# A change to a kernel

A Trainium2 kernel in raw Bass. Each change is traced through the code before it is run; then its result is given, and at the end why.

## The inputs

From the reference program:

~~~python
D_MODEL = 1024
BATCH = 1
SEQ = 512
DEPTH = 2
CTX_LEN = 256
GRID_W = 64
Q_BLOCK = 128
ROPE_THETA = 10000.0
EPS = 1e-6
F_GROUPS = 4
F_GROUP_DIM = 128
F_WIDTH = F_GROUPS * F_GROUP_DIM
MLA_HEADS = 8
MLA_Q_RANK = 256
MLA_KV_RANK = 256
MLA_NOPE_DIM = 64
MLA_ROPE_DIM = 32
MLA_QK_DIM = MLA_NOPE_DIM + MLA_ROPE_DIM
MLA_V_DIM = 64
MLA_WIDTH = MLA_HEADS * MLA_V_DIM
GQA_HEADS = 8
GQA_KV_HEADS = 2
GQA_GROUP = GQA_HEADS // GQA_KV_HEADS
GQA_HEAD_DIM = 64
GQA_WIDTH = GQA_HEADS * GQA_HEAD_DIM
GQA_KV_WIDTH = GQA_KV_HEADS * GQA_HEAD_DIM
N_BRANCHES = 3
D_FF = 4 * D_MODEL
N_MOD = 6
KV_COLS = MLA_KV_RANK + MLA_ROPE_DIM + 2 * GQA_KV_WIDTH
KV_SPLITS = (MLA_KV_RANK, MLA_KV_RANK + MLA_ROPE_DIM, MLA_KV_RANK + MLA_ROPE_DIM + GQA_KV_WIDTH)
REST_SPLITS = (F_WIDTH, F_WIDTH + MLA_Q_RANK, F_WIDTH + MLA_Q_RANK + GQA_WIDTH)
IN_COLS = KV_COLS + F_WIDTH + MLA_Q_RANK + GQA_WIDTH + N_BRANCHES * D_MODEL
HEAD_DIM = 64
N_A_LAYERS = DEPTH // 2
MEM_HEADS = 4
def setup_inputs(seed=0):
    out = dict(first_inputs(seed))
    for name, value in second_inputs(seed + 1).items():
        if name != "x":
            out[name + "_2"] = value
    return out
def setup_inputs(seed=0):
    import zlib
    import numpy as np
    out = dict(_drawn_inputs(seed))
    spreads = {}
    factors = {'ctx': 7.273,
     'b_ada': 4.072,
     'b_gate': 8.0,
     'mla_q_g': 8.0,
     'mla_kv_g': 8.0,
     'w_uq': 6.29,
     'w_uk': 6.879,
     'gqa_q_g': 8.0,
     'gqa_k_g': 8.0,
     'a_norm_2': 3.991,
     'a_q_norm_2': 8.0,
     'a_k_norm_2': 7.757,
     'a_lambda_q1_2': 3.689,
     'a_subln_2': 7.095,
     'kv_norm_2': 8.0,
     'b_norm_2': 8.0,
     'mem_norm_2': 8.0,
     'mem_q_norm_2': 8.0,
     'mem_k_norm_2': 8.0}
    for name, (base, spread) in spreads.items():
        noise = np.random.default_rng([zlib.crc32(name.encode()), seed]).standard_normal(out[name].shape)
        drawn = base * np.exp(spread * noise) if base else spread * noise
        out[name] = __import__('jax').numpy.asarray(drawn.astype(out[name].dtype))
    for name, factor in factors.items():
        out[name] = (out[name] * factor).astype(out[name].dtype)
    return out
~~~

## The kernel

This version passes the check below. Parts that the changes do not touch are left out, as marked.

~~~python
from collections import namedtuple
from contextlib import ExitStack, contextmanager
import itertools
from math import sqrt
import numpy as np
import concourse.bass as bass
from concourse import mybir
F32 = mybir.dt.float32
F32R = mybir.dt.float32r
I32 = mybir.dt.int32
ALU = mybir.AluOpType
ACT = mybir.ActivationFunctionType
AX_X = mybir.AxisListType.X
ds = bass.ds
P = 128
D = 1024
KD = D // P
S, M = 512, 256
T = S + M
XT, CT, NT = S // P, M // P, T // P
DEPTH = 2
# ... lines 22 to 34 left out
ALPHA = (2.0 * DEPTH) ** 0.25
# ... lines 36 to 52 left out
        self.sem, self.n = sem, 0
class Chain:
    def __init__(self, sem):
        self.sem, self.base, self.k = sem, 0, 0
    def link(self, eng, ins):
        self.k += 1
        ins.then_inc(self.sem, 1)
        eng.wait_ge(self.sem, self.base + self.k)
# ... lines 61 to 78 left out
def build(nc, A, out):
    ctx = ExitStack()
    with ctx:
# ... lines 82 to 89 left out
        def signal(name):
            return Signal(ctx.enter_context(nc.semaphore(name)))
# ... lines 92 to 99 left out
        U = placed("U", 34128)
        ident = sb("ident", P)
        rope = sb("rope", XT, 96)
        modc = sb("modc", DEPTH, 6 * KD, 2)
# ... lines 104 to 133 left out
        ps = ctx.enter_context(nc.psum_tensor("ps", [P, 8, 512], F32))
        x_d = nc.dram_tensor("x_scratch", (P, XT, D), F32).ap()
        hi_d = nc.dram_tensor("hi_scratch", (P, KD, T), F32).ap()
        mod_d = nc.dram_tensor("mod_scratch", (DEPTH, 2, 6 * D), F32).ap()
# ... lines 138 to 140 left out
        mm_done = signal("mm_done")
        evac_done = signal("evac_done")
# ... lines 143 to 151 left out
        root_ready = signal("root_ready")
        turn_done = signal("turn_done")
        turn_taken = signal("turn_taken")
        hi_ready = signal("hi_ready")
        ht_ready = signal("ht_ready")
        hi_stored = signal("hi_stored")
        dft_loaded = signal("dft_loaded")
        hi_back = signal("hi_back")
        scales_ready = signal("scales_ready")
        wo_loaded = signal("wo_loaded")
        g_loaded = signal("g_loaded")
        gb_loaded = signal("gb_loaded")
        gb_scaled = signal("gb_scaled")
        x_loaded = signal("x_loaded")
        ctx_loaded = signal("ctx_loaded")
        c_loaded = signal("c_loaded")
        bias_loaded = signal("bias_loaded")
        sil_ready = signal("sil_ready")
        bias_turned = signal("bias_turned")
        mod_turned = signal("mod_turned")
        mod_ready = signal("mod_ready")
        x_stored = signal("x_stored")
        x_back = signal("x_back")
        st_ready = signal("st_ready")
        p_ready = signal("p_ready")
        p_rounded = signal("p_rounded")
        p_split = signal("p_split")
        pv_done = signal("pv_done")
        m_ready = signal("m_ready")
        m_taken = signal("m_taken")
        n_ready = signal("n_ready")
        n_taken = signal("n_taken")
        row_loaded = signal("row_loaded")
        j_ready = signal("j_ready")
        j_rounded = signal("j_rounded")
        j_split = signal("j_split")
        v_rounded = signal("v_rounded")
        v_split = signal("v_split")
# ... lines 190 to 203 left out
        credited = [mm_done, evac_done, act_done, dve_done, xn_ready, scores_ready, o_done]
        dve_chain = Chain(ctx.enter_context(nc.semaphore("dve_chain")))
# ... lines 206 to 219 left out
        def split_operand(src, hi, lo, n):
            with block() as b:
                @b.scalar
                def _(act):
                    for k in range(KD):
                        act.activation(hi[:, k, 0:n], src[:, k, 0:n], ACT.Copy).then_inc(act_done.sem, 1)
                @b.vector
                def _(dve):
                    for k in range(KD):
                        dve.wait_ge(act_done.sem, act_done.n + k + 1)
                        last = dve.tensor_tensor(lo[:, k, 0:n], src[:, k, 0:n], hi[:, k, 0:n].bitcast(F32), ALU.subtract)
                    dve_chain.link(dve, last)
# ... lines 232 to 237 left out
        def first_loads(sp, wait):
            if at_stream[0] < len(streams):
                _, _, issue = streams[at_stream[0]]
                for s in range(SLOTS):
                    wait(s)
                    for d in issue(sp, s, s):
                        d.then_inc(ring_full[s].sem, 16)
        def gemm(G, mms, evac, depth, split=None, join=True, ready=None, loads=None, macs=None, behind=None, between=None):
            n, parts, issue = streams[at_stream[0]]
            at_stream[0] += 1
            with block(join) as b:
                @b.sync
                def _(sp):
                    for i in range(n // 2 - 1):
                        for s in range(SLOTS):
                            if macs:
                                macs.sp(sp, i * 2 + s)
                            sp.wait_ge(mm_done.sem, i * (2 * G) + mm_done.n + (s + 1) * G)
                            for d in issue(sp, s, i * 2 + s + 2):
                                d.then_inc(ring_full[s].sem, 16)
                    def free(s):
                        if macs:
                            macs.sp(sp, n - 2 + s)
                        sp.wait_ge(mm_done.sem, mm_done.n + (n - 1 + s) * G)
                    if loads:
                        loads(sp, free)
                    else:
                        first_loads(sp, free)
                @b.tensor
                def _(pe):
                    def body(i):
                        for s in range(SLOTS):
                            pe.wait_ge(ring_full[s].sem, i * (16 * parts) + ring_full[s].n + 16 * parts)
                            for g in range(G):
# ... lines 272 to 289 left out
                                last.then_inc(mm_done.sem, 1)
# ... lines 291 to 324 left out
                        b.vector(splitter)
                    else:
                        b.gpsimd(splitter)
                    for s in range(SLOTS):
                        w_rounded[s].n += pieces * n // 2
                        w_split[s].n += pieces * n // 2
            for s in range(SLOTS):
                ring_full[s].n += 16 * parts * (n // 2)
            mm_done.n += n * G
            evac_done.n += n * G
        def loop(n, body):
            for i in range(n // 2):
                body(i)
        MODROW = U[0:2, 6 * D:8 * D]
        BIAS = view(8 * D, DEPTH, P)
        sil = stat[:, 16:32].rearrange("p (k c) -> p k c", c=2)
        def start():
# ... lines 342 to 353 stand in the diff
                def _(act):
                    cc = stat[:, 0:16].rearrange("p (k c) -> p k c", c=2)
# ... lines 356 to 361 stand in the diff
                def _(pool):
                    for sg in credited:
                        pool.sem_inc(sg.sem, CREDIT)
                @b.vector
                def _(dve):
                    dve.memset(cst[:, 0:1], EPS)
                    dve.memset(cst[:, 1:2], 1.0)
                    for i in range(2):
                        for j in range(2):
                            dve.memset(pick[:, i, j:j + 1], 1.0 if i == j else 0.0)
# ... lines 372 to 378 stand in the diff
                    pe.wait_ge(bias_loaded.sem, 48)
                    for l in range(DEPTH):
                        last = pe.transpose(ps[:, 7, l * 6 * KD:(l + 1) * 6 * KD], BIAS[0:6 * KD, l, :],
                                            ident[0:6 * KD, 0:6 * KD])
                    last.then_inc(bias_turned.sem, 1)
                    pe.wait_ge(sil_ready.sem, 1)
                @b.vector
                def _(dve):
                    dve.wait_ge(bias_turned.sem, 1)
                    turned = ps[:, 7, 0:DEPTH * 6 * KD].rearrange("p (l j) -> p l j", l=DEPTH)
                    for c in range(2):
                        for part in range(6):
                            js = slice(part * KD, (part + 1) * KD)
                            last = dve.tensor_scalar(modc[:, :, js, c], turned[:, :, js], float(part % 3 == 1), None, ALU.add)
                    dve_chain.link(dve, last)
# ... lines 394 to 404 stand in the diff
                def _(pe):
                    pe.wait_ge(evac_done.sem, evac_done.n)
                    for j in range(2 * KD):
                        t = pe.transpose(ps[:, 7, 2 * j:2 * j + 2], MODROW[:, j * P:(j + 1) * P], ident[0:2, 0:2])
                    t.then_inc(mod_turned.sem, 1)
                @b.vector
                def _(dve):
                    dve.wait_ge(mod_turned.sem, 1)
                    m = modc[:, 0, 0:2 * KD, :]
                    dve.tensor_tensor(m, m, ps[:, 7, 0:4 * KD].rearrange("p (a b) -> p a b", b=2),
                                      ALU.add).then_inc(mod_ready.sem, 1)
        MAC_W = [view(30144 + i * 1024, 2, 512) for i in range(2)]
        MAC_ACC = view(32192, 2, 512)
        MAC_ROW = view(33216, 512)
        class Macs:
            done = 0
            def __init__(self, units, conds, bank, first=0):
                self.units, self.conds, self.bank, self.first = units, conds, bank, first
                self.base = Macs.done
                Macs.done += len(units)
                self.rows = {u: sum(p % 3 == 2 for _, p, _ in units[:u]) for u in range(len(units) + 1)}
                self.row_base = mac_stored.n // 16
# ... lines 427 to 436 left out
            def sp(self, sp, slot_index):
# ... lines 438 to 446 left out
                if u is not None:
                    l, part, half = self.units[u]
                    if part % 3 == 2:
                        col = part * D + half * 512
                        sp.wait_ge(mac_stored.sem, 16 * (self.row_base + self.rows[u]))
                        for r in range(2):
                            sp.dma_start(MAC_ROW[r:r + 1, :], A["b_ada"][l:l + 1, col:col + 512]).then_inc(mac_bias.sem, 16)
# ... lines 454 to 518 left out
                def _(sp):
                    with nc.allow_non_contiguous_dma("columns of small parameters"):
                        for part in range(2):
                            sp.dma_start(bgate[:, part, :], A["b_gate"][l].rearrange("(j p) -> p j", p=P)).then_inc(loaded.sem, 16)
                        sp.dma_start(gcol[:, 0:2], A["mla_kv_g"][l].rearrange("(j p) -> p j", p=P)).then_inc(loaded.sem, 16)
                        sp.dma_start(gcol[:, 2:4], A["mla_q_g"][l].rearrange("(j p) -> p j", p=P)).then_inc(loaded.sem, 16)
                    sp.dma_start(grow[:, 0, :], A["gqa_q_g"][l].partition_broadcast(P)).then_inc(loaded.sem, 16)
                    sp.dma_start(grow[:, 1, :], A["gqa_k_g"][l].partition_broadcast(P)).then_inc(loaded.sem, 16)
                    sp.wait_ge(loaded.sem, loaded.n + 96)
# ... lines 528 to 545 left out
        Pass = namedtuple("Pass", "xn turned taken hi ht var root")
# ... lines 547 to 553 left out
        def spread(dve, p, t, eps, j, square=False):
# ... lines 555 to 562 left out
            dve.wait_ge(root_ready.sem, p.root + j + 1)
# ... lines 564 to 567 left out
        def root(act, p, t, j):
            act.wait_ge(var_ready.sem, p.var + j + 1)
            act.activation(ROOT[:, t:t + 1], RSTD[:, t:t + 1], ACT.Sqrt).then_inc(root_ready.sem, 1)
# ... lines 571 to 574 left out
        def turn_tile(pe, p, n, xn, bank):
            pe.wait_ge(xn_ready.sem, p.xn + n + 1)
            if n >= 2:
                pe.wait_ge(turn_taken.sem, p.taken + n - 1)
            for k in range(KD):
                last = pe.transpose(ps[:, bank + k // 4, k % 4 * P:(k % 4 + 1) * P], xn[:, k * P:(k + 1) * P], ident[:, :])
            last.then_inc(turn_done.sem, 1)
        def place_tile(act, p, l, part, t, bank):
# ... lines 583 to 591 left out
            act.activation(HT_HI[:, :, tokens], HT[:, :, tokens], ACT.Copy).then_inc(hi_ready.sem, 1)
        def gain_tile(act, p, n, t, bank):
# ... lines 594 to 600 left out
            act.activation(HT_HI[:, :, tokens], HT[:, :, tokens], ACT.Copy).then_inc(hi_ready.sem, 1)
        def rest_tile(pool, p, t, n=None):
            tokens = slice(t * P, (t + 1) * P)
            pool.wait_ge(hi_ready.sem, p.hi + (t if n is None else n) + 1)
            pool.tensor_tensor(HT_LO[:, :, tokens], HT[:, :, tokens], HT_HI[:, :, tokens].bitcast(F32),
                               ALU.subtract).then_inc(ht_ready.sem, 1)
        def store_hi(sp, p):
            sp.wait_ge(hi_ready.sem, p.hi + NT)
            sp.dma_start(hi_d, HT_HI[:, :, :].bitcast(F32)).then_inc(hi_stored.sem, 16)
        XNS = view(0, NT, D)
        def first_ht():
            p = tile_pass(NT, NT)
            with block(False) as b:
                @b.vector
                def _(dve):
                    for t in range(NT):
                        if t == 0:
                            dve.wait_ge(x_loaded.sem, 16)
                        if t == XT:
                            dve.wait_ge(ctx_loaded.sem, 16)
# ... lines 621 to 631 stand in the diff
                def _(sp):
# ... lines 633 to 639 stand in the diff
                    act.wait_ge(mod_ready.sem, 1)
                    for t in range(NT):
                        place_tile(act, p, 0, 0, t, 2 * (t % 2))
                @b.gpsimd
                def _(pool):
                    for t in range(NT):
                        rest_tile(pool, p, t)
            loaded.n += 96
            hi_stored.n += 16
            return p
        HT_HI = rounded_view("ht_hi", "U", at_ot, KD, T)
        PROJECT_W = [rounded_view(f"project_w_hi{s}", "U", at_xn + D + s * KD * 320, KD * 320) for s in range(SLOTS)]
        def project(nt, width, col, dst, join=True, ready=None, macs=None):
            def mms(s, g, d):
                tokens = slice(g * P, (g + 1) * P)
                return [(4 + d, width, [p for k in range(KD) for p in parts(HT_HI[:, k, tokens], HT_LO[:, k, tokens],
                                                                           *weight_parts(s, PROJECT_W, width, k, 0, width))])]
            def evac(b, n):
                @b.scalar
                def _(act):
                    def body(i):
                        for s in range(2):
                            for g in range(nt):
                                d = s * nt + g
                                act.wait_ge(mm_done.sem, i * (2 * nt) + mm_done.n + d + 1)
                                act.activation(dst[:, g, ds(i * (2 * width) + col + s * width, width)],
                                               ps[:, 4 + d % 4, 0:width], ACT.Copy).then_inc(evac_done.sem, 1)
                    loop(n, body)
# ... lines 668 to 674 left out
        def fourier_loads(now):
            sp = nc.sync
            sp.wait_ge(xn_ready.sem, now.xn + NT)
# ... lines 678 to 681 left out
        def fourier(nt):
# ... lines 683 to 688 left out
            with block() as b:
                @b.sync
                def _(sp):
                    sp.wait_ge(hi_stored.sem, hi_stored.n)
                @b.tensor
                def _(pe):
                    def sums(i):
                        t0, n, toks, step, f = groups[i]
                        for trig in range(2):
# ... lines 698 to 704 left out
                            last.then_inc(mm_done.sem, 1)
                    def transform(i):
# ... lines 707 to 711 left out
                        last.then_inc(mm_done.sem, 1)
# ... lines 713 to 721 left out
                def _(act):
                    def sums(i):
                        t0, n, toks, step, f = groups[i]
                        half = toks // 2
                        for trig in range(2):
                            src, to = ps[:, 2 * (i % 2) + trig], AB[i % 2][:, trig]
                            act.wait_ge(mm_done.sem, mm_done.n + sums_at(i, trig))
                            act.activation(to[:, 0:half + 1], src[:, 0:half + 1], ACT.Copy, scale=sqrt(step))
                            act.activation(to[:, half + 1:toks], src[:, half - 1:0:-1], ACT.Copy,
                                           scale=(1 - 2 * trig) * sqrt(step)).then_inc(evac_done.sem, 1)
                    def transform(i):
                        t0, n, toks, step, f = groups[i]
                        act.wait_ge(mm_done.sem, mm_done.n + transform_at(i))
                        act.activation(FT[:, f, t0 * P:t0 * P + toks], ps[:, 4 + i % 2, 0:toks],
                                       ACT.Copy).then_inc(evac_done.sem, 1)
# ... lines 737 to 746 left out
            mm_done.n += 3 * N
# ... lines 748 to 819 left out
        def transposes(jobs, stores=()):
            with block() as b:
                @b.tensor
                def _(pe):
                    for n, (srcs, evs) in enumerate(jobs):
                        pe.wait_ge(evac_done.sem, evac_done.n + n - 3)
                        for i, src in enumerate(srcs):
                            w = src.shape[1]
                            last = pe.transpose(ps[0:w, 2 * (n % 4) + i // 4, (i % 4) * P:(i % 4 + 1) * P], src,
                                                ident[:, :])
                        last.then_inc(mm_done.sem, 1)
                @b.scalar
                def _(act):
                    for n, (srcs, evs) in enumerate(jobs):
                        act.wait_ge(mm_done.sem, mm_done.n + n + 1)
                        if before := sum(a < n and a % 2 == n % 2 for a, _, _ in stores):
                            act.wait_ge(tile_stored[n % 2].sem, tile_stored[n % 2].n + 16 * before)
                        for dst, (r0, r1), (c0, c1), gain in evs:
                            src = ps[r0:r1, 2 * (n % 4):2 * (n % 4) + 2, :].rearrange("p a b -> p (a b)")[:, c0:c1]
                            last = (act.activation(dst, src, ACT.Copy) if gain is None
                                    else act.activation(dst, src, ACT.Copy, scale=gain) if isinstance(gain, float)
# ... lines 841 to 843 left out
                def _(sp):
                    for after, dram, sbuf in stores:
                        sp.wait_ge(evac_done.sem, evac_done.n + after + 1)
                        sp.dma_start(dram, sbuf).then_inc(tile_stored[after % 2].sem, 16)
                    if stores:
                        for i in range(2):
                            sp.wait_ge(tile_stored[i].sem, tile_stored[i].n + 16 * sum(a % 2 == i for a, _, _ in stores))
            mm_done.n += len(jobs)
# ... lines 852 to 865 left out
        def up(nt, nq):
# ... lines 867 to 877 left out
            with block(False) as b:
                @b.tensor
                def _(pe):
                    for s in range(2):
                        pe.wait_ge(ring_full[s].sem, ring_full[s].n + 16 * parts)
                    for g, (pairs, cols, _, _) in enumerate(groups):
                        pe.wait_ge(evac_done.sem, evac_done.n + g - 7)
                        for k, (lhsT, rhs) in enumerate(pairs):
                            last = pe.matmul(ps[:, g % 8, 0:cols], lhsT, rhs, start=(k == 0), stop=(k == 1))
                        last.then_inc(mm_done.sem, 1)
                @b.scalar
                def _(act):
                    for g, (pairs, cols, dst, gain) in enumerate(groups):
                        act.wait_ge(mm_done.sem, mm_done.n + g + 1)
                        src = ps[:, g % 8, 0:cols]
                        if len(dst.shape) == 3:
                            src = src.rearrange("p (h d) -> p h d", d=NOPE)
                        (act.activation(dst, src, ACT.Copy) if gain is None else
                         act.activation(dst, src, ACT.Copy, scale=gain)).then_inc(evac_done.sem, 1)
                @b.sync
                def _(sp):
                    sp.wait_ge(mm_done.sem, mm_done.n + len(groups))
                    for d in streams[at_stream[0]][2](sp, 0, 0):
                        d.then_inc(ring_full[0].sem, 16)
# ... lines 902 to 919 left out
                def _(pool):
                    kr = P1[:, 0:nt, KR_COL:KR_COL + ROT]
                    for h in range(H):
                        last = pool.tensor_copy(KF[:, 0:nt, h, NOPE:QK], kr)
                    last.then_inc(ones_ready.sem, 1)
# ... lines 925 to 928 left out
            mm_done.n += len(groups)
# ... lines 930 to 953 left out
        def attend(l, nq):
# ... lines 955 to 1005 left out
            v_mm, v_evac = mm_done.n, evac_done.n
# ... lines 1007 to 1009 left out
            with block(False) as b:
                @b.sync
                def _(sp):
                    for h in range(HEADS):
                        past(sp, n_taken, nt_0, h + 1)
                        sp.dma_start(row(h)[:, 0:nq * P].rearrange("a (t q) -> a t q", q=P).bitcast(F32),
                                     NMT[0:nq, :].bitcast(F32)).then_inc(row_loaded.sem, 16)
                        if H < h <= H + 4:
                            past(sp, pv_done, pv_0, H * UH)
                            hi_again(sp, 2 * (h - H - 1))
                @b.tensor
                def _(pe):
                    def piece(h, i):
                        n = piece_at[h] + i
                        past(pe, j_split, js_0, n)
                        for what, tiles, at in piece_parts(h, i):
                            for t in tiles:
                                src = q_cols(h, t) if what == "q" else k_cols(h, t)
                                c = at + t % XT * P
                                last = pe.transpose(ps[0:QK if mla(h) else HD, 4, c:c + P], src, ident[:, :])
# ... lines 1030 to 1047 left out
                    def maxima_turned(h):
                        past(pe, m_taken, mt_0, (h + 1) * MM)
                        pe.transpose(ps[0:nq, 0, 0:P], NM[:, h % 2, 0:nq], ident[:, :]).then_inc(n_ready.sem, 1)
# ... lines 1051 to 1087 left out
                    def up_values(t):
# ... lines 1089 to 1092 left out
                        last.then_inc(mm_done.sem, 1)
# ... lines 1094 to 1112 left out
                def _(act):
                    def piece(h, i):
# ... lines 1115 to 1117 left out
                        for what, tiles, at in piece_parts(h, i):
# ... lines 1119 to 1121 left out
                            last = act.activation(dst[0:w, c0:c1], src, ACT.Copy)
                            if not mla(h):
                                again = KL[kbuf(h)][0:HD] if what == "k" else QH[h % HB][HD:P]
                                last = act.activation(again[:, c0:c1], src, ACT.Copy)
                        last.then_inc(j_rounded.sem, 1)
                    def exponentials(g):
# ... lines 1128 to 1135 left out
                        act.activation(PH[g % PB][:, :], PF[g % PB], ACT.Copy).then_inc(p_rounded.sem, 1)
# ... lines 1137 to 1146 left out
                    for n, (kind, h, i) in enumerate(prologue):
                        if kind == "piece":
                            piece(h, i)
                        if (t := value_tile(n)) is not None:
                            past(act, mm_done, v_mm, t + 1)
                            act.activation(VF[:, t, :], ps[:, 5 + t % 3, :], ACT.Copy).then_inc(evac_done.sem, 1)
# ... lines 1153 to 1275 left out
            for sg in (mm_done, evac_done):
# ... lines 1277 to 1303 left out
        def gated(l, nq, macs):
# ... lines 1305 to 1315 left out
            def evac(b, n):
                @b.scalar
                def _(act):
                    def body(i):
                        for s in range(2):
                            for g in range(G):
                                br, (c0, c1) = g % 3, halves[g // 3]
                                act.wait_ge(mm_done.sem, i * (2 * G) + mm_done.n + s * G + g + 1)
                                act.activation(SIG[br][:, 0:c1 - c0], ps[:, 2 * br, 0:c1 - c0], ACT.Sigmoid,
                                               bias=bgate[:, g // 3, ds(i * 2 + s + br * KD, 1)]).then_inc(act_done.sem, 1)
                    loop(n, body)
# ... lines 1327 to 1385 left out
        def mix_norm(l, nq, G, macs):
# ... lines 1387 to 1393 left out
            with block(False) as b:
                @b.tensor
                def _(pe):
                    for i, (t, h) in enumerate(order):
# ... lines 1398 to 1414 left out
                        if h == 0 and t >= 2:
                            turn_tile(pe, p, t - 2, mix_xn(l, t - 2), mix_turn_bank(l, t - 2))
# ... lines 1417 to 1454 left out
                def _(act):
                    act.wait_ge(mixed.sem, mixed_now)
                    act.wait_ge(ring_full[1].sem, ring_full[1].n + 16)
                    for q in range(W_PIECES // 2):
                        two = slice(q * 2 * WN // W_PIECES, (q + 1) * 2 * WN // W_PIECES)
                        act.activation(W_HI[1][:, two], ring[1][:, two], ACT.Copy).then_inc(w_rounded[1].sem, 1)
                    for t in range(nq):
# ... lines 1462 to 1465 left out
                        root(act, p, t, 2 * t)
                        root(act, p, t, 2 * t + 1)
# ... lines 1468 to 1512 left out
        def w2_chunk(sp, l, s, c, halves=1):
# ... lines 1514 to 1518 left out
        def mlp(l, nq, mix, wo_done_at):
# ... lines 1520 to 1529 left out
            h_ready, h_taken, a_ready = mm_done, evac_done, dve_done
# ... lines 1531 to 1534 left out
            more = l + 1 < DEPTH
# ... lines 1536 to 1548 left out
            with block(False) as b:
                @b.sync
                def _(sp):
# ... lines 1552 to 1570 left out
                    first_loads(sp, lambda s: sp.wait_ge(z_ready.sem, z_ready.n + LAST * Z))
# ... lines 1572 to 1575 left out
                    def _(sp):
                        sp.dma_start(x_d, X[:, 0:XT, :]).then_inc(x_stored.sem, 16)
                @b.tensor
                def _(pe):
                    def hidden(c):
                        w = W1 if c else W2
                        pe.wait_ge(split[w].sem, split[w].n + c)
                        for g in range(groups(c)):
                            f, (c0, c1) = g % CH, halves_of(c)[g // CH]
                            if c == 0 and g in late:
                                turn_tile(pe, mix, late[g], mix_xn(l, late[g]), mix_turn_bank(l, late[g]))
# ... lines 1587 to 1626 left out
                    for n, t in enumerate(mem):
                        turn_tile(pe, p, n, X[:, t, :], 2 * n)
# ... lines 1629 to 1634 left out
                    for z in range(Z):
                        if z >= 4:
                            output(z, (LAST - 1) * Z, [(LAST - 1, W2), (LAST, W1)])
                        if z % 2 == 0 and z >= 4:
                            turn_tile(pe, p, first + z // 2 - 2, xn, 2 * (z // 2 % 2))
                    for t in range(nq - 2, nq):
                        turn_tile(pe, p, first + t, xn, 2 * (t % 2))
                placed_at = {2: 2, 3: 3} if l else late
                @b.scalar
                def _(act):
# ... lines 1645 to 1649 left out
                    def round_(s, n, w=slice(0, WN)):
# ... lines 1651 to 1654 left out
                        act.activation(W_HI[s][:, w], ring[s][:, w], ACT.Copy).then_inc(rounded[s].sem, 1)
                    for c in range(CHUNKS):
                        if c == 4 and not more:
                            second_turns(act)
                        if c == 5:
                            for n, t in enumerate(mem):
                                root(act, p, t, n)
# ... lines 1662 to 1682 left out
                    for t in range(nq):
                        if t >= 2:
                            placed(t - 2)
                        root(act, p, t, first + 2 * t)
                        root(act, p, t, first + 2 * t + 1)
# ... lines 1688 to 1693 left out
                        else:
                            act.activation(xn, X[:, t, :], ACT.Copy, scale=RSTD[:, t:t + 1]).then_inc(xn_ready.sem, 1)
# ... lines 1696 to 1755 left out
                def _(pool):
                    for t in late.values():
                        rest_tile(pool, mix, t)
                    for n, t in enumerate(mem):
                        rest_tile(pool, p, t, n)
                    for t in range(nq):
                        rest_tile(pool, p, t, first + t)
# ... lines 1763 to 1868 left out
        def project2(tiles, width, src, dst, w_hi=None, join=True, ready=None, bank=0, behind=None, beside=None,
# ... lines 1870 to 1880 left out
            def evac(b, n):
                @b.scalar
                def _(act):
                    def body(i):
                        for s in range(2):
                            for g in range(n0):
# ... lines 1887 to 1889 left out
                                act.wait_ge(mm_done.sem, i * (2 * n0) + mm_done.n + d + 1)
                                act.activation(dst[:, g, ds(i * (2 * width) + s * width, width)],
                                               ps[:, bank + d % 4, 0:width], ACT.Copy).then_inc(evac_done.sem, 1)
# ... lines 1893 to 1895 left out
        def features(tiles, src, dst, func, w_hi, by="vector", beside=None, hi=None, lo=None, scale=1.0, join=True, gain=None,
# ... lines 1897 to 1900 left out
            def evac(b, n):
                @b.scalar
                def _(act):
                    for g in range(2 * tiles):
                        if beside:
                            beside(act, g)
                        act.wait_ge(mm_done.sem, mm_done.n + g + 1)
                        if hi:
                            act.activation(dst[:, g, :], ps[:, g % 4, :], func, scale=scale)
                            act.activation(hi[g][:, :], ps[:, g % 4, :], func, scale=scale).then_inc(evac_done.sem, 1)
                        else:
                            act.activation(dst[:, g, :], ps[:, g % 4, :], func).then_inc(evac_done.sem, 1)
                if hi:
                    @b.gpsimd
                    def _(pool):
                        for g in range(2 * tiles):
                            pool.wait_ge(evac_done.sem, evac_done.n + g + 1)
                            pool.tensor_tensor(lo[:, g, :], dst[:, g, :], hi[g][:, :].bitcast(F32), ALU.subtract)
# ... lines 1919 to 1927 left out
        class HeadNorms:
# ... lines 1929 to 1948 left out
            def root(self, act):
                act.wait_ge(var_ready.sem, self.var)
                act.activation(ROOT[:, 0:self.count], RS[:, 0:self.count], ACT.Sqrt).then_inc(root_ready.sem, 1)
# ... lines 1952 to 1977 left out
        class Out:
# ... lines 1979 to 1991 left out
            def round(self, act, i):
                act.wait_ge(ring_full[i].sem, self.full[i] + 16)
                for k in self.order:
                    act.activation(OUT_W[self.l][i][k][:, :], slot(i, KD, 512)[:, k, :], ACT.Copy).then_inc(w_rounded[i].sem, 1)
# ... lines 1996 to 2000 left out
            def products(self, pe, i, t, k):
# ... lines 2002 to 2006 left out
                if k == self.order[-1]:
                    last.then_inc(mm_done.sem, 1)
# ... lines 2009 to 2015 left out
            def finish(self, which, banks_read, entry=None):
                with block(entry is None) as b:
                    @b.sync
                    def _(sp):
                        first_loads(sp, lambda i: sp.wait_ge(mm_done.sem, mm_done.n + (i + 1) * XT))
                    @b.scalar
                    def _(act):
                        self.round(act, 1)
                    @b.tensor
                    def _(pe):
                        self.first(pe, which)
                        banks_read(pe)
                        pe.wait_ge(w_split[1].sem, self.split[1] + KD)
                        for t in range(XT):
                            for k in self.order:
                                self.products(pe, 1, t, k)
                            if entry and t >= 2:
                                entry.turn(pe, t - 2)
                    @b.vector
                    def _(dve):
                        self.rest(dve, 1)
                        for i in range(2):
                            for t in range(XT):
                                dve.wait_ge(mm_done.sem, mm_done.n + i * XT + t + 1)
# ... lines 2040 to 2048 left out
                mm_done.n += 2 * XT
        class Entry:
# ... lines 2051 to 2059 left out
            def turn(self, pe, t):
                turn_tile(pe, self.p, t, self.source(t), self.bank(t))
# ... lines 2062 to 2068 left out
            def place(self, act, t):
# ... lines 2070 to 2072 left out
                if t < XT:
                    first = B_FIRST[:, :, tokens], B_NEXT[:, :, tokens]
                    act.activation(first[0], four[0], ACT.Copy)
                    act.activation(first[1], four[1][:, 0:2, :], ACT.Copy)
                    act.activation(B_LAST[:, :, tokens], four[1][:, 2:4, :], ACT.Copy)
                    for i in range(2):
                        last = act.activation(HT[:, 4 * i:4 * i + 4, tokens], four[i], ACT.Copy)
# ... lines 2080 to 2101 left out
            def weights_rounded(self, act, q):
                act.wait_ge(w_scaled.sem, q + 1)
                c = slice(q * 768, (q + 1) * 768)
                act.activation(B_W[0][:, c], ring[0][:, c], ACT.Copy).then_inc(w_rounded[0].sem, 1)
# ... lines 2106 to 2141 left out
        def softmaxes(l, qm, out):
# ... lines 2143 to 2165 left out
            times = sorted(
# ... lines 2167 to 2177 left out
                [(ms_at[h] + 1, 5, "root", c, h) for h, c in enumerate(heads_done)] +
# ... lines 2179 to 2218 left out
            with block(False) as b:
# ... lines 2220 to 2231 left out
                def _(pe):
                    def piece(c, i):
                        n = 2 * c + i
                        past(pe, j_split, js_0, n)
                        for t in range(CT if i and jobs[c].mem else XT):
                            last = pe.transpose(ps[0:HD, 3, t * P:(t + 1) * P], k_cols(c, t) if i else q_cols(c, t), ident[:, :])
# ... lines 2238 to 2253 left out
                    def maxima_turned(c):
                        past(pe, m_taken, mt_0, max_at[c + 1])
                        pe.transpose(ps[0:XT, 0, 0:P], NM2[:, c % 2, :], ident[:, :]).then_inc(n_ready.sem, 1)
# ... lines 2257 to 2320 left out
                def _(act):
                    def piece(c, i):
# ... lines 2323 to 2325 left out
                        act.activation((kh if i else qh)[x][0:HD, 0:n], src, ACT.Copy)
                        again = kl[x][0:HD, 0:n] if i else qh[x][HD:P, 0:n]
                        act.activation(again, src, ACT.Copy).then_inc(j_rounded.sem, 1)
# ... lines 2329 to 2335 left out
                    def values_rounded(c):
# ... lines 2337 to 2339 left out
                        act.activation(hi, src, ACT.Copy).then_inc(v_rounded.sem, 1)
# ... lines 2341 to 2363 left out
                    for g in range(END):
# ... lines 2365 to 2367 left out
                        for kind, c, i in due(g, "piece", "v hi", "sums", "root"):
# ... lines 2369 to 2377 left out
                def _(dve):
# ... lines 2379 to 2435 left out
                    dve.wait_ge(mm_done.sem, mm_done.n)
# ... lines 2437 to 2722 left out
        def second_block():
            def ready(pe, g):
                if g == 0:
                    pe.wait_ge(z_taken.sem, z_taken.n)
                pe.wait_ge(ht_ready.sem, now.ht + CT + g + 1)
# ... lines 2728 to 2741 left out
            def beside(act, slot_index, g):
                if slot_index == 6 and g == 2:
                    differential.root(act)
# ... lines 2745 to 2761 left out
            features(3, split_b, K6, ACT.Copy, B_W, hi=K6H, lo=K6L, gain=2, join=False, ready=mem_placed)
# ... lines 2763 to 2773 left out
            def beside(act, g):
                if g == 1:
                    norms.root(act)
            heads_normed.n += 1
            features(3, split_b, Q6, ACT.Copy, B_W, beside=beside, hi=Q6H, lo=Q6L, scale=HD ** -0.5, gain=3, join=False,
# ... lines 2779 to 2784 left out
        def values_and_entry(entry):
# ... lines 2786 to 2795 left out
            def beside(act, slot_index, g):
                if slot_index == 1 and g == 3:
                    root(act, entry.p, XT + 1, XT + 1)
                    entry.place(act, XT)
            with block(False) as b:
                @b.scalar
                def _(act):
                    root(act, entry.p, 0, 0)
                    entry.weights_rounded(act, 0)
                    for t in range(1, XT):
                        entry.weights_rounded(act, t)
                        root(act, entry.p, t, t)
                        entry.place(act, t - 1)
                    root(act, entry.p, XT, XT)
                    entry.place(act, XT - 1)
                @b.gpsimd
                def _(pool):
                    entry.scaled(pool, 0)
                    for q in range(1, 4):
                        entry.scaled(pool, q)
                        entry.weights_rest(pool, q - 1)
                    entry.weights_rest(pool, 3)
                    for t in range(XT):
                        entry.rest(pool, t)
# ... lines 2820 to 2822 left out
                def _(act):
                    entry.place(act, XT + 1)
                @b.gpsimd
                def _(pool):
                    for t in range(XT, NT):
                        entry.rest(pool, t)
        def memory_and_queries(split_b, entry):
# ... lines 2830 to 2839 left out
            def evac(b, n):
                @b.scalar
                def _(act):
                    for s in range(2):
                        for g in range(4):
                            act.wait_ge(mm_done.sem, mm_done.n + s * 4 + g + 1)
                            dst = QM2[:, g, :] if s else MK[1][:, g % 2, g // 2 * 256:g // 2 * 256 + 256]
                            act.activation(dst, ps[:, g, 0:256], ACT.Copy).then_inc(evac_done.sem, 1)
# ... lines 2848 to 2856 left out
        def normed_heads(tiles, src, dst, w_hi, memory):
# ... lines 2858 to 2860 left out
                def _(dve):
                    dve.wait_ge(evac_done.sem, evac_done.n)
                    norms.squares(dve, range(2))
                    norms.means(dve)
                    norms.normed(dve)
                    norms.gained(dve)
                    dve.sem_inc(heads_normed.sem, 1)
            heads_normed.n += 1
            def beside(act, g):
                if g == 4:
                    norms.root(act)
            with block(False) as b:
                @b.scalar
                def _(act):
                    act.wait_ge(ring_full[0].sem, ring_full[0].n + 16)
                    for q in range(4):
                        piece = slice(q * tiles * 2 * P, (q + 1) * tiles * 2 * P)
                        act.activation(w_hi[0][:, piece], ring[0][:, piece], ACT.Copy).then_inc(w_rounded[0].sem, 1)
            features(tiles, src, dst, ACT.Silu, w_hi, ("rest", "gpsimd"), beside, join=False)
        stream(4, 1, columns(A["w_ada"][0], KD, 512))
        for l in range(DEPTH):
# ... lines 2882 to 2885 left out
        stream(8, 1, columns(A["a_w_in_2"][0], KD, 320))
        stream(2, 1, columns(A["mem_w_kv_2"][0], KD, 256))
        stream(2, 1, columns(A["a_w_in_2"][0], KD, 512, A_IN - D))
        stream(2, 1, columns(A["a_w_out_2"][0], KD, 512))
        def memory_issue(sp, s, load):
            if s == 0:
                return [sp.dma_start(slot(0, KD, 512), rows(A["mem_w_kv_2"][1]))]
            return [sp.dma_start(slot(1, KD, 256), rows(A["b_w_in_2"][0])[:, :, SB_H * HD:SB_H * HD + MEM_W])]
        stream(2, 1, columns(A["w_kv_shared_2"], KD, 384, SB_H * HD))
        stream(2, 1, columns(A["w_kv_shared_2"], KD, 384))
        stream(2, 1, memory_issue)
        stream(2, 1, columns(A["b_w_in_2"][0], KD, 384))
        stream(2, 1, columns(A["b_w_in_2"][0], KD, 512, B_IN - D))
        stream(2, 1, columns(A["b_w_out_2"][0], KD, 512))
        start()
        now = first_ht()
        for l in range(DEPTH):
# ... lines 2903 to 2908 stand in the diff
            fourier_loads(now)
            project(nq, REST // 4, KV_COLS, P1, False, macs=early)
            fourier(nq)
            latents(NT, nq)
            up(NT, nq)
            attend(l, nq)
            macs = Macs([(l, part, half) for part in (2, 3, 4, 5) for half in range(2)], 1 if last else 2, 7)
            G = gated(l, nq, macs)
            mix, wo_done_at = mix_norm(l, nq, G, macs)
            now = mlp(l, nq, mix, wo_done_at)
        second_block()
        with block() as b:
            @b.sync
            def _(sp):
                sp.dma_start(out.rearrange("a (t p) d -> p (a t) d", p=P), X[:, 0:XT, :]).then_inc(stored.sem, 16)
                sp.wait_ge(stored.sem, stored.n + 16)
def constants():
# ... lines 2926 to 2941 left out
    return {
# ... lines 2943 to 2945 left out
        "ident": np.eye(P, dtype=np.float32),
# ... lines 2947 to 2963 left out
~~~

## The check

Each version is built for the chip and then run in the instruction-level simulator with its race detector on. The run must end, and the outputs must be finite and agree with the reference within bounds. A version can fail by a data race, a semaphore race, a deadlock, NaN or inf, wrong values, a read of memory that it has not written, or a refusal by the build. The simulator fills memory that was never written with NaN and refuses most reads of bytes that still belong to an earlier tile.

## Change 1, to the kernel above

~~~diff
--- before.py
+++ after.py
@@ -342,12 +342,8 @@
             with block(False) as b:
                 @b.sync
                 def _(sp):
-                    sp.dma_start(ident[:, :], A["ident"]).then_inc(bias_loaded.sem, 16)
-                    for l in range(DEPTH):
-                        sp.dma_start(BIAS[0:6 * KD, l, :], A["b_ada"][l].rearrange("(j p) -> j p", p=P)
-                                     ).then_inc(bias_loaded.sem, 16)
+                    first_loads(sp, lambda s: None)
                     sp.dma_start(X[:, 0:XT, :], A["x"].rearrange("a (t p) d -> p (a t) d", p=P)).then_inc(x_loaded.sem, 16)
-                    first_loads(sp, lambda s: None)
                     sp.dma_start(X[:, XT:NT, :], A["ctx"].rearrange("a (t p) d -> p (a t) d", p=P)).then_inc(ctx_loaded.sem, 16)
                     sp.dma_start(rope[:, :, :], A["rope"].rearrange("(t p) c -> p t c", p=P)).then_inc(loaded.sem, 16)
                 @b.scalar
@@ -356,6 +352,10 @@
                     with nc.allow_non_contiguous_dma("columns of the conditionings"):
                         act.dma_start(cc[:, :, 0:1], A["c"].rearrange("a (k p) -> p k a", p=P)).then_inc(c_loaded.sem, 16)
                         act.dma_start(cc[:, :, 1:2], A["c_ctx"].rearrange("(k p a) -> p k a", p=P, a=1)).then_inc(c_loaded.sem, 16)
+                    act.dma_start(ident[:, :], A["ident"]).then_inc(bias_loaded.sem, 16)
+                    for l in range(DEPTH):
+                        act.dma_start(BIAS[0:6 * KD, l, :], A["b_ada"][l].rearrange("(j p) -> j p", p=P)
+                                      ).then_inc(bias_loaded.sem, 16)
                     act.wait_ge(c_loaded.sem, 32)
                     act.activation(stat[:, 16:32], stat[:, 0:16], ACT.Silu).then_inc(sil_ready.sem, 1)
                 @b.gpsimd
@@ -372,7 +372,7 @@
             loaded.n += 16
             for sg in credited:
                 sg.n += CREDIT
-        def ada_first():
+        def ada_first(p):
             with block(False) as b:
                 @b.tensor
                 def _(pe):
@@ -394,11 +394,15 @@
             def mms(s, g, d):
                 return [(5 + d, 512, [(sil[:, k, :], slot(s, KD, 512)[:, k, :]) for k in range(KD)])]
             def evac(b, n):
-                @b.vector
-                def _(dve):
+                @b.scalar
+                def _(act):
                     for c in range(n):
-                        dve.wait_ge(mm_done.sem, mm_done.n + c + 1)
-                        dve.tensor_copy(MODROW[:, c * 512:(c + 1) * 512], ps[0:2, 5 + c % 2, :]).then_inc(evac_done.sem, 1)
+                        act.wait_ge(mm_done.sem, mm_done.n + c + 1)
+                        act.activation(MODROW[:, c * 512:(c + 1) * 512], ps[0:2, 5 + c % 2, :], ACT.Copy
+                                       ).then_inc(evac_done.sem, 1)
+                        if c < 3:
+                            root(act, p, 2 * c, 2 * c)
+                            root(act, p, 2 * c + 1, 2 * c + 1)
             gemm(1, mms, evac, 2, None, False)
             with block(False) as b:
                 @b.tensor
@@ -621,11 +625,7 @@
                         spread(dve, p, t, EPS, t)
                         dve.tensor_scalar(XNS[:, t, :], X[:, t, :], MV[:, t, 0:1], RSTD[:, t:t + 1],
                                           ALU.subtract, ALU.mult).then_inc(xn_ready.sem, 1)
-                @b.scalar
-                def _(act):
-                    for t in range(NT):
-                        root(act, p, t, t)
-            ada_first()
+            ada_first(p)
             with block(False) as b:
                 small(0, b)
                 @b.sync
@@ -633,7 +633,7 @@
                     store_hi(sp, p)
                 @b.tensor
                 def _(pe):
-                    for t in range(NT):
+                    for t in range(2):
                         turn_tile(pe, p, t, XNS[:, t, :], 2 * (t % 2))
                 @b.scalar
                 def _(act):
@@ -2903,6 +2903,8 @@
             last = l == DEPTH - 1
             nq = XT if last else NT
             def ready(pe, g):
+                if l == 0 and g + 2 < NT:
+                    turn_tile(pe, now, g + 2, XNS[:, g + 2, :], 2 * (g % 2))
                 pe.wait_ge(ht_ready.sem, now.ht + g + 1)
             project(NT, KV_COLS // 2, 0, P1, False, ready)
             early = Macs([(1, part, half) for part in (0, 1) for half in range(2)], 2, 0) if l == 0 else None
~~~

### Trace

**Step 1, the diff by hunk.**
- `start`, sync: `first_loads` goes first; `ident` and the two `BIAS` loads leave the SP queue.
- `start`, scalar: those three DMAs are issued from ACT after the `cc` loads, still on `bias_loaded` (16 each, 48 in all).
- `ada_first(p)`: takes the tile pass as a parameter.
- `evac` in `ada_first`: the copies of `ps[0:2, 5 + c % 2, :]` into `MODROW` move from vector to scalar. `root` for tiles 2c and 2c+1 is interleaved for c = 0, 1, 2.
- `first_ht`: the scalar block of six roots is removed.
- `first_ht`: PE turns only tiles 0 and 1 up front (banks 0 to 3).
- `ready` in the layer loop: for l = 0 and g = 0..3, PE turns tile g + 2 before waiting on `ht_ready`.

**Step 2, the moved loads.** PE waits `bias_loaded` 48, which is all three DMAs at their full count, so their order and queue do not matter. The `BIAS` destination `view(8 * D, DEPTH, P)` and `ident` are each written once. The ACT queue may issue DMAs (HWDGE). The `c_loaded` wait of 32 still covers both `cc` loads before Silu. `x_loaded` and `ctx_loaded` stay on SP, and the vector waits of 16 still match. `first_loads` waits on nothing here, so SP reaches X in every case. These hunks hold.

**Step 3, can the interleaved roots deadlock?** Vector runs `spread` for tile 0, which publishes a variance and waits `root_ready` at p.root + 1. Scalar gives root 0 only after `mm_done.n + 1`. That count comes from PE, which first waits `bias_loaded` 48, then `sil_ready` 1, then the ring slot. None of those comes from vector. The printed `ada_first` PE block signals `bias_turned` but does not wait for vector to use it.
- c = 0: scalar copies and signals `evac_done`, then root 0. Vector finishes tile 0 and starts tile 1, `var_ready` reaches p.var + 2, and root 1 runs.
- c = 1: roots 2 and 3, the same way.
- c = 2: roots 4 and 5; tile 4 needs `ctx_loaded`, which SP delivers without waiting.
- c = 3: copy only.
The counts reach 6 roots and 4 evacuations. PE has two banks, 5 and 6, and each is released by scalar's increments. There is no cycle.

**Step 4, operands of the new evacuation.** ScalarE may read fp32 from PSUM and write SBUF. `MODROW` is `U[0:2, 6D:8D]`, four pieces of 512 covering 2048 columns, clear of `XNS` at columns 0 to 6D. PE reads `MODROW` after waiting `evac_done.n`, which `gemm` has already raised by 4, so all four copies are complete. That read is legal and ordered.

**Step 5, which waits left vector with the evacuation?** Three accesses to bank 7 matter here:
- PE writes `ps[:, 7, l * 6 * KD:(l + 1) * 6 * KD]`, columns 0 to 95, and signals `bias_turned`.
- Vector reads them as `turned = ps[:, 7, 0:DEPTH * 6 * KD]` in twelve `tensor_scalar` operations.
- After the gemm PE writes `ps[:, 7, 2 * j:2 * j + 2]` for j = 0..15, columns 0 to 31 on all partitions, behind only `pe.wait_ge(evac_done.sem, evac_done.n)`.

Before the change, vector itself raised `evac_done`. Its copies followed the twelve reads in program order, and `dve_chain.link(dve, last)` made vector wait for the last read before the first copy. So `evac_done` + 4 implied that bank 7 had been read.

**Step 6, does scalar's signal imply the same?** Scalar's last link with vector before the fourth evacuation is root 5, `act.wait_ge(var_ready.sem, p.var + j + 1)` with j = 5. `spread` of tile 5 publishes that variance. After it vector still has to:
- wait `root_ready` at p.root + 6;
- finish `spread`;
- run the [128, 1024] `tensor_scalar` into `XNS[:, 5, :]`;
- wait `bias_turned`;
- run the twelve reads of bank 7.

Scalar meanwhile finishes root 5 and needs only `mm_done` + 4 and one 512-wide copy before it raises `evac_done`. PE then starts the sixteen transposes into bank 7. No semaphore goes from vector's reads to PE before these writes. `mod_turned` runs from PE to vector, afterwards, and `mod_ready` is later still.

**Step 7, could something else close the gap?** The gemm and both neighbouring blocks are opened with `False` for the join. The body of `block` is left out, but the explicit semaphores at every hand-over, and roots interleaved across blocks, show that engines are not joined there. A full join of vector before the gemm would itself deadlock: vector needs roots that only the gemm's evac gives. `ready`, `split`, `loads` and `macs` are all absent from `gemm(1, mms, evac, 2, None, False)`. So the write is unordered with the reads, on overlapping columns 0 to 31. The Trainium skill's PSUM page says that a TensorE write and a VectorE read of one bank × quadrant must be semaphore-guarded, even at different columns. If PE wins, `modc` takes transposed MODROW numbers in place of bias. That outcome depends on timing, while the missing order does not.

**Step 8, the delayed turns.** `turn_tile` for n = g + 2 waits `turn_taken` at p.taken + g + 1, which scalar's `place_tile` of tile g gives. Tiles 2 to 5 use banks 0 to 3, and project uses 4 to 7. By g = 3 all six are turned, before bank 4 has to be reused at g = 4. A question remains: project's weight rounding and splitting. If scalar or gpsimd does it in program order after all six places or rests, g = 0 products would wait for tile 5, which PE turns only at g = 3. The lines that assign those engines are left out, so this stays open and carries no weight as a certainty.

**Step 9, weighing.** The bank 7 conflict rests on printed lines alone, is present on every schedule as a missing edge, and is met during the first modulation, before any project work. The possible cycle of step 8 would come later in the program and rests on unseen lines. The forecast is that the race detector reports PE's write of bank 7 against vector's reads of `turned`.

Verdict before the run: it fails with a data race (chance of passing: 5 in 100).

### Result

The version failed with a data race.

~~~text
PsumBankConflict: PSUM bank conflict (core 0): PE WRITE(ps) and the earlier DVE READ(ps) both use PSUM bank 7, partitions 0-31, and nothing orders them: the earlier instruction is DVE instruction #72 and engine PE is only synchronized with DVE instructions through #55.
Prior Instruction I-363 : DVE TensorScalarPtr out=[dt.float32@modc_set+81:[[192, 128], [96, 2], [2, 8]]] in=[dt.float32@ps_set+3624:[[4096, 128], [48, 2], [1, 8]], 0] op0=AluOpType.add reverse0=False op1=AluOpType.bypass reverse1=False apply_transpose=False is_tensor_scalar_addr=False is_scalar_tensor_tensor=False is_tensor_tensor_scan=False negate_second_output=False  update:S[dve_chain]++1
Current Instruction I-434 :  PE Matmult wait:S[evac_done]>=36 out=[dt.float32@ps_set+3584:[[4096, 128], [1, 2]]] in=[dt.float32@ident_set:[[128, 2], [1, 2]], dt.float32@U_set+6144:[[34128, 2], [1, 128]]] start_tensor_calc=True stop_tensor_calc=True is_transpose=True tile_size=(32, 128) tile_position=(0, 0) 
~~~

## Trying a fix

Steps 5 to 7 already found this fault. DVE #72 is the twelfth read of `turned`; PE's first `MODROW` transpose writes bank 7 behind only `evac_done` >= 36, now raised by scalar. PE is ordered only through DVE #55. A repair that keeps bank 7 for both must carry completion of the bias reads to PE.

~~~diff
--- before.py
+++ after.py
@@ -392,4 +392,5 @@
                             last = dve.tensor_scalar(modc[:, :, js, c], turned[:, :, js], float(part % 3 == 1), None, ALU.add)
                     dve_chain.link(dve, last)
+                    dve.sem_inc(bias_turned.sem, 1)
             def mms(s, g, d):
                 return [(5 + d, 512, [(sil[:, k, :], slot(s, KD, 512)[:, k, :]) for k in range(KD)])]
@@ -409,4 +410,5 @@
                 def _(pe):
                     pe.wait_ge(evac_done.sem, evac_done.n)
+                    pe.wait_ge(bias_turned.sem, 2)
                     for j in range(2 * KD):
                         t = pe.transpose(ps[:, 7, 2 * j:2 * j + 2], MODROW[:, j * P:(j + 1) * P], ident[0:2, 0:2])
~~~

`bias_turned` reaches 2 only after `dve_chain` confirms the last bias read, so bank 7 is free before PE writes it. Vector's own wait for 1 precedes its increment. PE has finished the gemm by then, and scalar supplies all six roots, so this wait makes no cycle. The risks are another left-out use of `bias_turned`, and the delayed turns of step 8, whose weight rounding is not printed; the latter weighs more. Chance of passing: 80 in 100.

The patched version passed the check.

The run confirms that the new edge from vector's bias reads to PE orders the bank 7 pair, and that neither left-out uses of `bias_turned` nor the delayed turns spoil the check; the patched version was not run on a chip. The patch cures the fault. It gives up only the unordered overlap of PE's first `MODROW` transposes with vector's reads, and keeps every hunk of the change.

## Why change 1 failed

The deciding rule is that two engines on one PSUM bank and quadrant must be ordered, even at different columns. It is in the message and on the Trainium skill's PSUM page. Before the change vector's own program order, behind `dve_chain.link(dve, last)`, protected these lines.

By that page a chip would be harmed if the accesses met: `PSUM_COLLISION` and wrong read data. PE's columns also overlap the earlier reads, so `modc` could take modulation values as bias.

The trace in hindsight. The forecast was right. Steps 5 and 6 decided it, and they hold. Recounted: four copies raise `evac_done` by 4, which fits the 36 in the message if `CREDIT`, whose line is left out, is 32. Step 7 inferred unjoined blocks from a left-out `block`; the message confirms that no join orders the pair. Its argument that a join before the gemm would starve vector of roots holds, but it does not exclude a join after the gemm, which only the message rules out. Step 9 is therefore wrong to say that the conflict rests on printed lines alone: it also rested on what the left-out `block` does. Step 8's open doubt about delayed turns rested on left-out lines; the patched version keeps those turns and ends, so no deadlock lies there in the simulator.

To carry over. When a PSUM evacuation moves from one engine to another, list every wait on its semaphore and check what else the old engine had finished by program order before raising it, including reads of other banks that a later PE write reuses.
